# A change to a kernel

A Trainium2 kernel in Tile. Each change is traced through the code before it is run; then its result is given, and at the end why.

## The inputs

From the reference program:

~~~python
D_MODEL = 1024
BATCH = 1
SEQ = 2048
DEPTH = 1
EPS = 1e-6
N_HEADS_ATT = 8
N_KV_HEADS = 2
HEAD_DIM_ATT = 64
GROUP_SIZE = N_HEADS_ATT // N_KV_HEADS
WINDOW = 128
BLOCK = 128
N_HEADS_M = 4
HEAD_DIM_M = 128
CHUNK = 128
CONV_WIDTH = 3
ATT_Q = N_HEADS_ATT * HEAD_DIM_ATT
ATT_KV = N_KV_HEADS * HEAD_DIM_ATT
M_W = N_HEADS_M * HEAD_DIM_M
MIX_WIDTH = ATT_Q + M_W
N_GATES = 4 * N_HEADS_M
IN_SIZES = [ATT_Q, ATT_KV, ATT_KV, M_W, M_W, M_W, M_W, N_GATES]
IN_COLS = int(sum(IN_SIZES))
IN_SPLITS = [int(s) for s in np.cumsum(IN_SIZES)[:-1]]
D_FF = ((8 * D_MODEL // 3 + 255) // 256) * 256
N_MOD = 6
kernel_name = "hymba_style_attn_mlstm_encoder_layer"
_drawn_inputs = setup_inputs
def setup_inputs(seed: int = 0) -> dict:
    key = jax.random.key(seed)
    ks = jax.random.split(key, 20)
    nrm = lambda k, shape, scale: jax.random.normal(k, shape, jnp.float32) * scale
    gain = lambda k, shape: 1.0 + 0.02 * jax.random.normal(k, shape, jnp.float32)
    fb = jnp.linspace(3.0, 6.0, N_HEADS_M, dtype=jnp.float32)
    b_gates = jnp.concatenate([
        nrm(ks[8], (DEPTH, N_HEADS_M), 0.1),
        fb + nrm(ks[9], (DEPTH, N_HEADS_M), 0.1),
        nrm(ks[10], (DEPTH, N_HEADS_M), 0.1),
        fb + nrm(ks[11], (DEPTH, N_HEADS_M), 0.1),
    ], axis=-1)
    return {
        "x": nrm(ks[0], (BATCH, SEQ, D_MODEL), 1.0),
        "c": nrm(ks[1], (BATCH, D_MODEL), 1.0),
        "w_mod": nrm(ks[2], (DEPTH, D_MODEL, N_MOD * D_MODEL), D_MODEL ** -0.5),
        "b_mod": nrm(ks[3], (DEPTH, N_MOD * D_MODEL), 0.02),
        "g_norm1": gain(ks[4], (DEPTH, D_MODEL)),
        "w_in": nrm(ks[5], (DEPTH, D_MODEL, IN_COLS), D_MODEL ** -0.5),
        "conv_w": nrm(ks[6], (DEPTH, CONV_WIDTH, 2 * M_W), CONV_WIDTH ** -0.5),
        "conv_b": nrm(ks[7], (DEPTH, 2 * M_W), 0.02),
        "b_gates": b_gates,
        "sink": nrm(ks[12], (DEPTH, N_HEADS_ATT), 0.5),
        "g_attn_out": gain(ks[13], (DEPTH, ATT_Q)),
        "g_mlstm_out": gain(ks[14], (DEPTH, M_W)),
        "w_out": nrm(ks[15], (DEPTH, MIX_WIDTH, D_MODEL), MIX_WIDTH ** -0.5),
        "g_norm2": gain(ks[16], (DEPTH, D_MODEL)),
        "w_ffn_in": nrm(ks[17], (DEPTH, D_MODEL, 2 * D_FF), D_MODEL ** -0.5),
        "w_ffn_out": nrm(ks[18], (DEPTH, D_FF, D_MODEL), D_FF ** -0.5),
        "g_final": gain(ks[19], (D_MODEL,)),
    }
def setup_inputs(seed=0):
    import zlib
    import numpy as np
    out = dict(_drawn_inputs(seed))
    spreads = {}
    factors = {'g_norm1': 6.535,
     'conv_b': 200.0,
     'sink': 8.0,
     'g_attn_out': 63.798,
     'g_mlstm_out': 100.645,
     'g_norm2': 13.715,
     'g_final': 22.283}
    for name, (base, spread) in spreads.items():
        noise = np.random.default_rng([zlib.crc32(name.encode()), seed]).standard_normal(out[name].shape)
        drawn = base * np.exp(spread * noise) if base else spread * noise
        out[name] = __import__('jax').numpy.asarray(drawn.astype(out[name].dtype))
    for name, factor in factors.items():
        out[name] = (out[name] * factor).astype(out[name].dtype)
    return out
~~~

## The kernel

This version passes the check below. Parts that the changes do not touch are left out, as marked.

~~~python
import math
from collections import deque
from contextlib import ExitStack
from itertools import chain, islice
import concourse.bass as bass
import concourse.tile as tile
from concourse import mybir
from concourse.masks import make_identity
from concourse._compat import with_exitstack
F32 = mybir.dt.float32
F32R = mybir.dt.float32r
BF16 = mybir.dt.bfloat16
I32 = mybir.dt.int32
AF = mybir.ActivationFunctionType
ALU = mybir.AluOpType
MUL, ADD, SUB, MAX, MIN = ALU.mult, ALU.add, ALU.subtract, ALU.max, ALU.min
PSUM = bass.MemoryType.PSUM
DRAM = bass.MemoryType.DRAM
P = 128
T = 2048
D = 1024
KT = D // P
NT = T // P
NB = T // 512
DFF = 2816
HA, KV, HD = 8, 2, 64
HM = 4
EPS = 1e-6
NEG = -1e30
C_QA, C_KA, C_VA, C_QM, C_KM, C_VM, C_OM, C_G = 0, 512, 640, 768, 1280, 1792, 2304, 2816
@with_exitstack
def hybrid_layer_kernel(
    ctx: ExitStack, tc: tile.TileContext,
    x, c, w_mod, b_mod, g_norm1, w_in, conv_w, conv_b, b_gates, sink,
    g_attn_out, g_mlstm_out, w_out, g_norm2, w_ffn_in, w_ffn_out, g_final, out,
):
    nc = tc.nc
# ... lines 38 to 77 left out
    def rsqrt(pl, v, n, d, tag, bufs=2):
        vv, hh, yi, a = (pl.tile([P, n], dt, tag=tag + i, name=tag + i, bufs=bufs)
# ... lines 80 to 87 left out
        for _ in range(3):
# ... lines 89 to 92 left out
    fill = deque()
    soon = []
    def put_soon(k, f, *args):
        soon.append([k, f, args])
    def beat(k=1):
# ... lines 98 to 101 left out
        for _, f, args in sorted(due, key=lambda e: e[0]):
            f(*args)
    def pull(n=1):
        while n > 0:
            if not fill:
                n -= 1
                beat()
            elif next(fill[0], None) is None:
                fill.popleft()
            else:
                n -= 1
                beat()
    def finish_fill(g):
        while any(f is g for f in fill):
            pull()
    def split(src, hi, lo):
        act.activation(hi, src, AF.Copy)
        dve.tensor_tensor(lo, src, hi.bitcast(F32), SUB)
    xs, s2s = ExitStack(), ExitStack()
    hp = ctx.enter_context(tc.tile_pool(name="big", bufs=1, side="left"))
    def big(i, name, shape=(P, 2, 512), dt=F32R):
        return hp.tile(list(shape), dt, tag=f"big{i}", name=name)
    class Kt:
        def __init__(self, n, name):
            self.t = [[big(8 * n + 4 * z + i, name) for i in range(4)] for z in range(2)]
# ... lines 127 to 129 left out
    def squares(pl, xt):
        ssq = pl.tile([P, 4], F32, tag="ssq", name="ssq")
        for i in range(4):
            square(pl, xt, i, ssq)
        return ssq
    def square(pl, xt, i, ssq):
        jk = pl.tile([P, D], BF16, tag="junk", name="junk", bufs=1)
# ... lines 137 to 148 left out
    def turned_split(pl, xt, k, gs, shift, dst):
        t = pl.tile([P, 512], F32, tag="ntmp", name="ntmp", bufs=2)
# ... lines 151 to 153 left out
    wm_slots = deque(range(8, 16))
    def load_mod(m, z):
        r = []
        for k in range(0, KT, 2):
            w = big(wm_slots[0], "wmod", (P, 2, 512), F32)
            wm_slots.rotate(-1)
            sp.dma_start(w, w_mod[k * P:(k + 2) * P, m * D + z * 512:m * D + (z + 1) * 512]
                         .rearrange("(k p) c -> p k c", p=P))
            r.append(w)
        return r
    def mod_sum(pl, m, z, ws_, n_pe):
        acc = pl.tile([P, 512], F32, tag="macc", name="macc")
# ... lines 166 to 172 left out
        if n_pe:
# ... lines 174 to 177 left out
            row = pl.tile([1, 512], F32, tag="mrow", name="mrow", bufs=1)
# ... lines 179 to 192 left out
    wslots = deque()
    def cols_steps(c0):
        pl, i = wslots[0]
        wslots.rotate(-1)
        r = pl.tile([P, D], F32, tag="wraw", name="wraw", bufs=1)
# ... lines 198 to 200 left out
        hi = pl.tile([P, D], F32R, tag=f"w{i}h", name="whi", bufs=1)
        lo = pl.tile([P, D], F32R, tag=f"w{i}l", name="wlo", bufs=1)
        act.activation(hi, r, AF.Copy)
        for u in range(4):
            q = slice(u * 256, (u + 1) * 256)
            pool.tensor_tensor(lo[:, q], r[:, q], hi[:, q].bitcast(F32), SUB)
            yield v(hi), v(lo)
    def proj_cols(c0):
        *_, w = cols_steps(c0)
        return w
    ready, coming = deque(), deque()
    def next_cols():
        w = ready.popleft()
        if coming and not ready:
            g = cols_steps(coming.popleft())
            put_soon(6, next, g)
            for u in range(3):
                put_soon(40 + 5 * u, next, g)
            put_soon(55, lambda: ready.append(next(g)))
        return w
    maskb = cp.tile([P, 2, P], F32, name="maskb")
    s1 = xs.enter_context(tc.tile_pool(name="sx", bufs=2, side="left", reuse_waits="tile"))
    with tc.tile_pool(name="sw", bufs=2, side="right", reuse_waits="tile") as sw:
# ... lines 224 to 227 left out
        c8 = s1.tile([8, P], F32, name="c8", bufs=1)
        rows = [s1.tile([n, P], F32, name="rows", bufs=1) for n in (N_A, N_B)]
# ... lines 230 to 232 left out
        def load_x(n):
            r = []
            for i in range(4):
                t = (big(20 + 4 * n + i, "xt", (P, D), F32) if n in (1, 2) else
                     s1.tile([P, D], F32, tag="x4", name="xt", bufs=4))
                sp.dma_start(t, x[(4 * n + i) * P:(4 * n + i + 1) * P, :])
                r.append(t)
# ... lines 240 to 244 left out
        cc8 = s1.tile([P, KT], F32, name="cc8", bufs=1)
        th = s1.tile([P, KT], F32, name="th", bufs=1)
# ... lines 247 to 268 left out
        def load_nat(z):
            w4 = w_in[z * 512:(z + 1) * 512].rearrange("(k p) c -> p k c", p=P)
            r = [big(16 + 4 * z, "wnr", (P, 4, 144), F32)] + [big(17 + 4 * z + i, "wnr", (P, 2, 512), F32) for i in range(2)]
# ... lines 272 to 288 left out
        def norm1(n, xt):
            hT.append(Kt(n, f"hT{n}"))
            if n > 1:
                scaled(xt, rsqrt(s1, ssq2 if n == 2 else squares(s1, xt), 4, D, "rs"))
            yield True
            for k in range(KT):
                turned_split(s1, xt, k, gs1, mod[:, 0, :], hT[n])
                yield True
        wrow = deque(["big24", "big25", "big26", "big27"])
        def mod_row(m):
            for z in range(2):
                acc = sw.tile([P, 512], F32, tag="macc", name="macc", bufs=1)
                if m == 2:
                    br = s1.tile([1, 512], F32, tag="mrow", name="brow", bufs=1)
                    sp.dma_start(br, b_mod[:, m * D + z * 512:m * D + (z + 1) * 512])
                for k in range(0, KT, 2):
                    w = (hp if "b" in wrow[0] else sw if "m" in wrow[0] else wp).tile([P, 2, 512], F32, tag=wrow[0], name="wmod", bufs=1)
                    wrow.rotate(-1)
# ... lines 307 to 314 left out
                lo = sw.tile([P, 512], F32R, tag="maccl", name="maccl", bufs=1)
                split(acc, hi, lo)
# ... lines 317 to 319 left out
                pe.matmul(ps, ones_r, lo, start=False, stop=True)
# ... lines 321 to 341 left out
        wn.append(load_nat(1))
# ... lines 343 to 346 left out
        hT.append(Kt(0, "hT0"))
        ms = {m: mod_sum(s1, m, 0, wm[m, 0], 4 * m) for m in (1, 0)}
# ... lines 349 to 354 left out
        def turn(k):
            t = s1.tile([P, 512], F32, tag="ntmp", name="ntmp", bufs=2)
# ... lines 357 to 361 left out
        def prods(k, tiles):
            for i in tiles:
                deque(nat_mm(0, i, *ops[i], (k,)), 0)
# ... lines 365 to 376 left out
        ssq = squares(s1, x0)
        r = rsqrt(s1, ssq, 4, D, "rs")
        next(ms[1])
        scaled(x0, r, True)
        next(ms[0])
        next(ms[1])
# ... lines 383 to 385 left out
        next(ms[0])
        next(ms[1])
        small_lo(0)
        nat_lo(0)
        next(ms[0])
# ... lines 391 to 394 left out
        acc = [s1.tile([P, 512], F32, tag="macc", name="macc") for _ in range(2)]
# ... lines 396 to 416 left out
        ssq1, ssq2 = (s1.tile([P, 4], F32, tag="ssq", name="ssq") for _ in range(2))
        for i in range(3):
            square(s1, xts[1], i, ssq1)
# ... lines 420 to 436 left out
        square(s1, xts[1], 3, ssq1)
# ... lines 438 to 443 left out
        r1 = rsqrt(s1, ssq1, 4, D, "rs")
# ... lines 445 to 450 left out
        for i in range(4):
            square(s1, xts[2], i, ssq2)
# ... lines 453 to 457 left out
        for n in range(NB):
            if n + 1 < NB:
                nrm = norm1(n + 1, xts[n + 1])
                next(nrm)
            if n == 0:
                xts.append(load_x(3))
# ... lines 464 to 467 left out
            for i in range(4):
# ... lines 469 to 479 left out
                for j, _ in enumerate(nat_mm(n, i, pa, pv, range(6 if tt < 3 else 0, KT))):
                    if ev and j % ev == ev - 1:
                        next(nrm, None)
                if tt == 8:
                    deque(nrm, 0)
                    wrow = deque(["w1h", "w1l", "wm0", "wm1"])
                    xs.close()
                    wp = ctx.enter_context(tc.tile_pool(name="w", bufs=1, side="left", reuse_waits="tile"))
                    wslots.extend([(wp, 0), (wp, 1)])
                    vecs = chain.from_iterable(mod_row(m) for m in (3, 4))
# ... lines 490 to 498 left out
                if tt < 9 or tt % 2 == 0:
                    next(vecs, None)
                sp.dma_start(vst_d[tt * P:(tt + 1) * P], vs.bitcast(F32))
                sp.dma_start(vaug_d[tt * P:(tt + 1) * P], va)
        deque(vecs, 0)
        dve.scalar_tensor_tensor(gs2, mod[:, 4, :], 1.0, cols[:, O_G2:O_G2 + KT], ADD, MUL)
    s2 = s2s.enter_context(tc.tile_pool(name="s2", bufs=2, side="right", reuse_waits="tile"))
# ... lines 506 to 512 left out
    def conv_tile(j, h):
# ... lines 514 to 526 left out
        for n in range(NB):
            ps = bank("g", "gps")
            yield from proj_mm(ps, w, n)
# ... lines 530 to 540 left out
    def qk_att(pl, tags, j):
        w = next_cols()
        for n in range(NB):
            ps = bank("g", "gps")
            yield from proj_mm(ps, w, n)
            ts = slice(n * 512, (n + 1) * 512)
            if tags is None:
                t = pl.tile([P, 2, 512], F32R, tag="mamm"[n % 2 * 2:][:2], name="qhl")
                hi, lo = t[:, 0], t[:, 1]
            else:
                hi = pl.tile([P, 512], F32R, tag=tags[0][0], name="qhi", bufs=tags[0][1])
                lo = pl.tile([P, 512], F32R, tag=tags[1][0], name="qlo", bufs=tags[1][1])
            s = 0.125 if j < 4 else 1.0
            act.activation(hi, ps, AF.Copy, scale=s)
            put_soon(6, dve.scalar_tensor_tensor, lo, ps, s, hi.bitcast(F32), MUL, SUB)
            at = 8
            for i in range(2):
                rs = slice(i * 64, (i + 1) * 64)
                for y, t in enumerate((hi, lo)):
                    for z in range(1 if j < 4 else 2):
                        o = qst_d[2 * j + i, y * 64:(y + 1) * 64, ts] if j < 4 else kst_d[i, y, z * 64:(z + 1) * 64, ts]
                        at += 2
                        put_soon(at, sp.dma_start, o, t[rs].bitcast(F32))
    oslots = deque()
    def o_tiles(heads, blocks, ws_):
        if not ws_:
            ws_.extend(proj_cols(C_OM + h * P) for h in heads)
        for n in blocks:
            for h, w in zip(heads, ws_):
                ps = bank("g", "gps")
# ... lines 571 to 577 stand in the diff
    def tick():
        due = [f for k, f in later if k <= 0]
        later[:] = [[k - 1, f] for k, f in later if k > 0]
        for f in due:
            f()
    def load_v(h, n):
        va = s2.tile([P, 4, 129], F32, tag="mv", name="mv", bufs=2)
        sp.dma_start(va, vaug_d[n * 512:(n + 1) * 512, h, :].rearrange("(c p) d -> p c d", p=P))
        return va
    def load_qk(h, j, n):
        t = s2.tile([P, 512], F32, tag="mqk", name="mqk", bufs=4)
        sp.dma_start(t, qk_d[j, h, n])
        return t
    def load_last(h):
        return {NB - 1: (load_qk(h, 1, NB - 1), load_v(h, NB - 1))}
    def mlstm(h, nb, nf, last):
        DS = float(128 ** -0.5)
        row = lambda d, cc: d * 64 + h * NT + cc
        cb = s2.tile([P, NT, 129], F32, tag="cb", name="cb", bufs=1)
        eTv = eT.rearrange("p (d r) -> p d r", d=2)
        def load_bc(cc):
            bc = s2.tile([P, 4, P], F32, tag="bc", name="bc", bufs=3)
            sp.dma_start(bc.rearrange("p j t -> p (j t)"), bc_d[h, cc].rearrange("j t -> (j t)").partition_broadcast(P))
            return bc
        kns = {}
        def k_chunk(k_c, va_c, d, cc):
            kn = kns.get(cc)
            if kn is None:
                tp = bank("a", "ktp")
                pe.transpose(tp[:, :P], k_c, ident)
# ... lines 608 to 626 left out
        todo = deque()
        blk.update(last)
        for cc in list(range(NT - 1, 0, -1)) + [0, 0, 0]:
# ... lines 630 to 639 left out
            if cc:
                todo.append((cc, *k_chunk(blk[n][0][:, i * P:(i + 1) * P], blk[n][1][:, i, :], 1, cc)))
                pull(nb - nb // 2)
            if len(todo) > 2 or (todo and not cc):
# ... lines 644 to 650 left out
                pull(nb // 2)
# ... lines 652 to 685 left out
        def products(cc, sc, qs, va_c):
            n, i = divmod(cc, 4)
            num = bank("c", "num").rearrange("p (d w) -> p d w", d=2)
            for d in range(2):
# ... lines 690 to 693 left out
                pull(1)
# ... lines 695 to 705 left out
            if i == 3:
                put_soon(8, scaled_rows, hst, ssq)
                later.append([10 if n == NB - 1 and h + 1 < HM else 5, lambda: store(n, hst)])
# ... lines 709 to 711 left out
        def store(n, hst):
# ... lines 713 to 715 left out
            og = s2.tile([P, 512], F32, tag="og", name="og", bufs=1)
            act.activation(og, tp, AF.Copy, scale=gml[:, h:h + 1])
            put_soon(4, sp.dma_start, mxm_d[n, :, :, h], og.rearrange("p (c t) -> p c t", c=4))
        for cc in range(NT + 1):
# ... lines 720 to 723 left out
            if cc < NT:
                new, kv = scores(cc)
                pull(4)
                if kv:
                    state(cc, kv)
            pull(nf - 6)
# ... lines 730 to 744 left out
    class Unit:
# ... lines 746 to 751 left out
        def score(self, g):
# ... lines 753 to 761 left out
            self.p.append(p)
# ... lines 763 to 774 left out
        def transpose(self, i):
# ... lines 776 to 781 left out
            lo = s3.tile([P, 512], F32R, tag="aptl", name="aptl", bufs=3)
            split(tp, hi, lo)
            self.pt.append((hi, lo))
        def values(self, i):
# ... lines 786 to 789 left out
            hi, lo = self.pt[i]
            pe.matmul(self.o, self.v[:, i, :], hi, start=(i == 0), stop=False)
            pe.matmul(self.o, self.v[:, i, :], lo, start=False, stop=(i == self.nk - 1))
            if i == self.nk - 1:
                t = s3.tile([64, 512], F32, tag="at", name="at")
# ... lines 795 to 800 left out
    def gt(name, w=1):
        t = gbig[:, next(free), :P]
# ... lines 803 to 900 left out
    def w_out_gate(c_):
        gb = (wp.tile([P, 2, 256], F32, tag="oth", name="gb", bufs=1) if c_ else
              s2.tile([P, 2, 256], F32, tag="og", name="gb", bufs=1))
# ... lines 904 to 906 left out
    def w_out_ops():
        at_ = [(c_, k) for c_ in range(2) for k in range(4)]
        ready, gb = deque([w_out_load(*at_[0])]), [w_out_gate(0)]
        ready.append(w_out_load(*at_[1]))
        gb.append(w_out_gate(1))
        out_ = ()
        for n, (c_, k) in enumerate(at_):
# ... lines 914 to 924 left out
            if 0 < n < len(at_) - 1:
                ready.append(w_out_load(*at_[n + 1]))
# ... lines 927 to 942 left out
    due = [0, next(steps[1])]
# ... lines 944 to 951 left out
    for i in range(2 * 96 + 60):
        for j, g in enumerate(steps):
            while due[j] <= i:
                due[j] = next(g)
        if i == 150:
            t = s2.tile([P, 512], F32, tag="og", name="mqk", bufs=1)
# ... lines 958 to 961 left out
        pull(1)
# ... lines 963 to 966 left out
    def o_first():
        yield from o_tiles((0,), range(NB), [next_cols()])
    fill.append(o_first())
    oslots.append((wp, "oth"))
# ... lines 971 to 975 left out
    for _ in range(6):
        tick()
        pull(5)
# ... lines 979 to 984 left out
    m1 = m1s.enter_context(tc.tile_pool(name="m1", bufs=1, side="right", reuse_waits="tile"))
    s3 = s3s.enter_context(tc.tile_pool(name="s3", bufs=2, side="right", reuse_waits="tile"))
# ... lines 987 to 999 left out
    second = [qk_att(m1, None, j) for j in (3,)]
# ... lines 1001 to 1007 left out
    def start_wo(u):
        hl = [[big(4 * u + 2 * z + i, "wo") for i in range(2)] for z in range(2)]
        wo.append(hl)
        for i in range(2):
            sp.dma_start(hl[1][i].bitcast(F32), wo_d[u, 2 * i:2 * i + 2].rearrange("k p t -> p k t"))
    def finish_wo(u):
        for hi, lo in zip(*wo[u]):
            act.activation(hi, lo.bitcast(F32), AF.Copy)
            dve.tensor_tensor(lo, lo.bitcast(F32), hi.bitcast(F32), SUB)
    class Pair:
        def __init__(self, p):
            self.tt = TO[2 * p]
            self.pl = m1 if p % 2 else mx if p else w0
            self.ops, self.order = {}, deque((0, 1, 4, 3, 2, 5, 6) if p else range(7))
        def load_a(self):
            self.a = self.pl.tile([P, 2, 4, P], F32, tag="ma", name="ma", bufs=1)
            sp.dma_start(self.a.rearrange("p i k t -> p (i k) t"),
                         mxa_d.rearrange("n (k p) t -> (n k) p t", p=P)[4 * self.tt:4 * self.tt + 8].rearrange("a p t -> p a t"))
        def load_m(self):
            self.m = self.pl.tile([P, 2, 4, P], F32, tag="mm", name="mm", bufs=1)
            sp.dma_start(self.m, mxm_d[self.tt // 4, :, self.tt % 4:self.tt % 4 + 2])
        def load_gate(self):
            self.og = wp.tile([P, 2, 4, P], F32, tag="wraw", name="og", bufs=1)
            sp.dma_start(self.og, og_d[self.tt // 4, :, self.tt % 4:self.tt % 4 + 2])
        def square(self, i, sq):
            act.activation(sq, self.a[:, i], AF.Square)
            pool.tensor_tensor(sq[:, 0:2], sq[:, 0:2], sq[:, 2:4], ADD)
            pool.tensor_tensor(sq[:, 0], sq[:, 0], sq[:, 1], ADD)
        def diagonal(self, r, dg):
            self.dg = dg
            for i in range(2):
                dve.tensor_scalar(dg[:, i], ident, r[:, i:i + 1], None, MUL)
        def scale(self):
            rb = bank("c", "arb")[:, :256].rearrange("p (i t) -> p i t", i=2)
            for i in range(2):
                pe.matmul(rb[:, i], ones, self.dg[:, i], start=True, stop=True)
            self.a11, self.a21, self.a12, self.a22 = (t[:, i].rearrange("p k t -> p (k t)") for t in (self.a, self.m) for i in range(2))
            self.s2 = None
            for k in range(4):
                dve.scalar_tensor_tensor(self.a[:, :, k], self.a[:, :, k], cols[:, O_GA + k:O_GA + k + 1], rb, MUL, MUL)
        def gate(self):
            dve.scalar_tensor_tensor(self.m, self.og, 1.0, self.m, ADD, MUL)
        def sums(self, s2_):
            self.s2 = s2_
            pool.tensor_tensor(self.a21, self.a11, self.a21, SUB)
            pool.tensor_tensor(s2_, self.a22, self.a21, SUB)
        def s1(self):
            pool.tensor_tensor(self.a11, self.s2, self.a11, ADD)
        def s4(self):
            pool.tensor_tensor(self.a12, self.a12, self.s2, SUB)
        def hi(self):
            u = self.u = self.order.popleft()
            self.f = (self.a11, self.a12, self.s2, self.a11, self.a21, self.a12, self.a22)[u]
            self.ops[u] = mring_tile(("mA11", "mA12", "mS2", "mS1", "mS3", "mS4", "mA22")[u])
            act.activation(self.ops[u][:, 0, :], self.f, AF.Copy)
        def lo(self):
            t = self.ops[self.u]
            dve.tensor_tensor(t[:, 1, :], self.f, t[:, 0, :].bitcast(F32), SUB)
        def both(self):
            self.hi()
            self.lo()
    def columns(ps, i, sq):
        pe.matmul(ps[:, i:i + 1], sq[:, 0], ones[:, 0:1], start=True, stop=True)
    w0s = ExitStack()
    w0 = w0s.enter_context(tc.tile_pool(name="w0", bufs=1, side="left", reuse_waits="tile"))
    def first_pair(cur):
        cur.load_a()
        cur.load_m()
        cur.t = t = w0.tile([P, 4, P], F32, name="ms0")
        yield True
        for i in range(2):
            for k in (0, 2):
                yield True
                act.activation(t[:, 0:2], cur.a[:, i, k:k + 2], AF.Square)
                f, g = (t[:, 0], t[:, 1]) if k == 0 else (t[:, 2 + i], t[:, 0])
                dve.tensor_tensor(t[:, 2 + i], f, g, ADD)
                if k:
                    dve.tensor_tensor(t[:, 2 + i], t[:, 2 + i], t[:, 1], ADD)
        while lasts[0] in fill:
            yield True
        for u in range(2):
            start_wo(u)
        cur.load_gate()
        yield True
        yield True
        cur.gate()
        nx2.load_gate()
    nxt, nx2 = Pair(0), Pair(1)
    chain0 = first_pair(nxt)
    order = [(bi, kv) for kv in range(KV) for bi in range(NT)]
    ahead = deque(att_loads(*o) for o in order[:2])
    pull(36)
    u1 = u2 = None
    for s_ in range(len(order) + 2):
        if s_ + 2 == NT:
            for g in second:
                finish_fill(g)
            beat(1 << 20)
        u0 = None
        if s_ < len(order):
            u0 = Unit(*ahead.popleft())
        for g in range(4):
            if u0:
                u0.score(g)
            pull(1)
            if u2 and g < 3:
                u2.values(g)
        if s_ + 2 < len(order):
            ahead.append(att_loads(*order[s_ + 2]))
        if u0:
            u0.normalize(s_ in (0, len(order) - 1))
        pull(1)
        for i in range(3):
            if u1:
                u1.transpose(i)
            pull(1 if i == 0 or i == 2 and s_ % 2 else 2)
        u2, u1 = u1, u0
        if s_ > 20:
            next(chain0, None)
        if s_ == 25:
            nx2.load_a()
            nx2.load_m()
    assert next(chain0, None) is None and len(wo) == 2
    finish_wo(0)
    finish_wo(1)
    s3s.close()
# ... lines 1134 to 1140 stand in the diff
        return pl.tile([P, 2, 512], F32R, tag=tag, name=name, bufs=1)
    def load_xr(tt):
        xr = mx.tile([P, D], F32, tag="xr", name="xr", bufs=5)
        sp.dma_start(xr, x[tt * P:(tt + 1) * P, :])
        return xr
    def ms2():
        return mx.tile([P, 512], F32, tag="ms2", name="ms2", bufs=1)
    def diag():
        return mx.tile([P, 2, P], F32, tag="dg", name="dg")
    def out_proj(pr, xr, after):
        M0, M1 = slice(0, 512), slice(512, 1024)
        b1, b2, b5 = bank("g", "ops"), bank("c", "ops"), bank("a", "ops")
        for u, (ps, first, i, m) in enumerate(((b1, True, 0, M0), (b2, True, 0, M0), (b1, False, 0, M1), (b5, True, 1, M1),
                                               (b1, False, 1, M1), (b5, False, 0, M1), (b1, False, 1, M0))):
            w, (hi, lo) = pr.ops[u], wo[u]
            for k in range(4):
                ks = slice(k * P, (k + 1) * P)
                mm3(ps, w[:, 0, ks], w[:, 1, ks], hi[k // 2][:, k % 2, :], lo[k // 2][:, k % 2, :],
                    first and k == 0, k == 3, True)
                if k == 3:
                    dve.tensor_tensor(xr[i][:, m], xr[i][:, m], ps, ADD)
                    if u > 4:
                        i = u - 5
                        sp.dma_start(x1_d[(pr.tt + i) * P:(pr.tt + i + 1) * P, :], xr[i])
                    after(u)
                yield True
    rest = ExitStack()
    rest.enter_context(tc.manual_schedule(engines={getattr(mybir.EngineType, e) for e in ("DVE", "Activation", "Pool", "SP")}))
    w1 = w0s.enter_context(tc.tile_pool(name="w1", bufs=2, side="left", reuse_waits="tile"))
    nx3 = Pair(2)
    xr = [load_xr(nxt.tt)]
# ... lines 1172 to 1178 stand in the diff
    for i in range(2):
        columns(ps, 2 + i, sq[:, i])
    r = rsqrt(w0, ps[:, :4], 4, 512, "ar", 1)
    nxt.diagonal(r[:, 0:2], nxt.t[:, 0:2])
    nx2.diagonal(r[:, 2:4], diag())
# ... lines 1184 to 1190 stand in the diff
    nxt.both()
    nxt.s1()
    nxt.s4()
    nx2.gate()
    pull(12)
    nx2.scale()
    pull(12)
    finish_wo(2)
    finish_fill(lasts[2])
    for u in (4, 5):
        start_wo(u)
    xr.append(load_xr(nxt.tt + 1))
# ... lines 1203 to 1214 stand in the diff
    start_wo(6)
    OPS = ("B11", "B21", "T2", "T1", "T3", "B22", "T4")
    class Rows:
        def __init__(self, p, xr):
            self.xr, self.z, self.cs = xr, p // 2, slice(p % 2 * 256, p % 2 * 256 + 256)
            self.ssq = xd.tile([P, 2], F32, tag="ssq", name="ssq")
            self.t, self.n = [], 0
        def square(self, i):
            jk = xd.tile([P, D], BF16, tag="junk", name="junk", bufs=1)
            act.activation(jk, self.xr[i], AF.Square, accum_out=self.ssq[:, i:i + 1])
        def scale(self, r):
            for i in range(2):
                act.activation(self.xr[i], self.xr[i], AF.Copy, scale=r[:, i:i + 1])
        def new(self):
            return xd.tile([P, 512], F32, tag="n2", name="n2", bufs=9)
        def ops(self, u, k):
            return hop_d[0, OPS.index(u), k:k + 2, :, self.cs].rearrange("k p t -> p k t")
        def put(self, u, k, t):
            sp.dma_start(self.ops(u, k), t.rearrange("p (k t) -> p k t", k=2))
        def turn(self, k):
            t = self.new()
            ps = bank("bd"[self.n % 2], "trn")
            self.n += 1
            for j in range(4):
                pe.transpose(ps[:, j * P:(j + 1) * P], self.xr[j % 2][:, (k + j // 2) * P:(k + j // 2 + 1) * P], ident)
            for j in range(2):
                act.activation(t[:, j * 256:j * 256 + 256], ps[:, j * 256:j * 256 + 256], AF.Identity,
                               bias=mod[:, 3, k + j:k + j + 1], scale=gs2[:, k + j:k + j + 1])
            return t
        def step(self, i):
            if self.z == 0:
                if i in (16, 18, 20, 22):
                    self.t.append(self.turn(i - 16))
# ... lines 1248 to 1251 left out
            if i == 8:
                for g in (0, 2):
                    for u in ("B11", "B21"):
                        t = self.new()
                        sp.dma_start(t.rearrange("p (k t) -> p k t", k=2), self.ops(u, g))
                        self.t.append(t)
# ... lines 1258 to 1262 left out
            if i in (20, 25):
                g = 2 * (i > 20)
                b11, b12, b22 = self.t[g], self.b12, self.b22
                t3 = wp.tile([P, 512], F32, tag="oth", name="n3", bufs=1) if g else self.new()
# ... lines 1267 to 1269 left out
                t4 = self.t[g + 1]
                self.done = [("B22", g, b22), ("T3", g, t3), ("T1", g, b12), ("T2", g, b11)]
                if g:
                    put_off.append(lambda: pool.tensor_tensor(t4, t4, b11, SUB))
                    put_off.append(lambda: self.put("T4", g, t4))
                else:
                    pool.tensor_tensor(t4, t4, b11, SUB)
                    self.done.append(("T4", g, t4))
# ... lines 1278 to 1280 left out
    def norm2(hh, z, tags, lead):
        n = BO[2 * hh + z]
        xt = [pools["ff"].tile([P, D], F32, tag="xt", name="x1t", bufs=4) for _ in range(4)]
# ... lines 1284 to 1287 left out
        for _ in range(lead):
# ... lines 1289 to 1306 left out
        else:
            for k in range(4):
                b11, b21, b12, b22, t3 = (new() for _ in range(5))
# ... lines 1310 to 1324 left out
    def refill_ops(hh):
        hls = []
        def start(u):
            hls.append([[big(4 * u + 2 * z + i, OPS[u]) for i in range(2)] for z in range(2)])
            for i in range(2):
                sp.dma_start(hls[u][1][i].bitcast(F32), hop_d[hh, u, 2 * i:2 * i + 2].rearrange("k p t -> p k t"))
        def finish(u):
            for hi, lo in zip(*hls[u]):
                act.activation(hi, lo.bitcast(F32), AF.Copy)
                dve.tensor_tensor(lo, lo.bitcast(F32), hi.bitcast(F32), SUB)
        return hls, finish, start
    ring = deque([("big", f"big{i}") for i in range(28, 32)] + [("w", f"w{i}{z}") for i in (1, 0) for z in "hl"]
                 + [("xp", f"r{i}") for i in range(4)])
    pools = {"w": wp, "big": hp}
    def ring_tile(name, shape=(P, 2, 512)):
        pl, tag = ring[0]
        ring.rotate(-1)
        return pools[pl].tile(list(shape), F32R, tag=tag, name=name, bufs=1)
    def load_raw(j):
        v = lambda t: t.rearrange("p (k c) -> p k c", c=P)
        g = wp.tile([P, D], F32, tag="wraw", name="graw", bufs=1)
        a21 = wp.tile([P, 512], F32, tag="oth", name="A21", bufs=1)
        cg, cu = (slice(o + j * P, o + (j + 1) * P) for o in (0, DFF))
        sp.dma_start(v(g), w_ffn_in[:, cg].rearrange("(k p) c -> p k c", p=P))
        sp.dma_start(v(a21), w_ffn_in[0:512, cu].rearrange("(k p) c -> p k c", p=P))
        return (g, a21) if "ff" not in pools and j else (g, a21, load_a22(j))
    def load_a22(j):
        a22 = (pools["ff"].tile([P, 512], F32, tag="tm", name="A22r", bufs=2) if "ff" in pools else
               xd.tile([P, 512], F32, tag="n2", name="A22r", bufs=9))
        sp.dma_start(a22.rearrange("p (k c) -> p k c", c=P),
                     w_ffn_in[512:1024, DFF + j * P:DFF + (j + 1) * P].rearrange("(k p) c -> p k c", p=P))
        return a22
    def weights(raw, early=False, add=pool):
        g, a21, a22 = raw
        a11, a12 = g[:, :512], g[:, 512:]
        ws_ = {}
        def part(n, f):
            t = ws_[n] = ring_tile(n)
            act.activation(t[:, 0, :], f, AF.Copy)
            dve.tensor_tensor(t[:, 1, :], f, t[:, 0, :].bitcast(F32), SUB)
        f1, f2 = (xd.tile([P, 512], F32, tag="n2", name="sf", bufs=9) if early else
                  pools["ff"].tile([P, 512], F32, tag="sf", name="sf", bufs=2) for _ in range(2))
        add.tensor_tensor(f1, a21, a22, ADD)
        add.tensor_tensor(f2, f1, a11, SUB)
        part("A11", a11)
        yield True
        part("A12", a12)
        add.tensor_tensor(a21, a11, a21, SUB)
        yield True
        add.tensor_tensor(a12, a12, f2, SUB)
        part("S2", f2)
        yield True
        part("S1", f1)
        yield True
        part("S3", a21)
        yield True
        part("S4", a12)
        yield True
        part("A22", a22)
        yield [ws_[n] for n in ("A11", "A12", "S2", "S1", "S3", "S4", "A22")]
    NPR, KH, raws, put_off = NT // 2, DFF // P // 2, [], []
    xds = ExitStack()
    HI, LO = (5, 12, 17, 19, 21, 23, 25), (5, 13, 18, 20, 22, 24, 26)
    FIRST = (1, 2, 5, 8, 16, 20, 24)
    rows = None
    for p in range(NPR):
        cur, nxt, nx2, xr0 = nxt, nx2, nx3, xr
        prev, rows, at = rows, None, 8 + int(bool(put_off)) if p else 17
        after = lambda u: None
        if p == NPR - 1:
            hop, finish_op, refill = refill_ops(0)
            def after(u):
                if u == 6:
                    raws.append(load_raw(KH))
                refill(u)
                if u > 2:
                    finish_op(u - 3)
            first_w = weights(first_raw, True)
        fill.append(out_proj(cur, xr0, after))
        for i in range(28):
            if i == 0 and p:
                xr0.append(load_xr(cur.tt + 1))
            if i == 0 and nx2:
                nx2.load_m()
            if i == 12 and nx2:
                nx2.load_gate()
            if i == 9 and nxt:
                xr = [load_xr(nxt.tt)]
            if i == 19:
                nx3 = Pair(p + 3) if p + 3 < NPR else None
                if nx3:
                    nx3.load_a()
            if i == 8 and p == NPR - 2:
                first_raw = load_raw(0)
            pull(1)
            if p == 0:
                if i in (4, 14):
                    for hi, lo in zip(*wo[5 + i // 14]):
                        act.activation(hi, lo.bitcast(F32), AF.Copy)
                if i in (6, 16):
                    for hi, lo in zip(*wo[5 + i // 16]):
                        dve.tensor_tensor(lo, lo.bitcast(F32), hi.bitcast(F32), SUB)
                if i in (1, 8, 10):
                    cur.both()
                if i == 20:
                    w0s.close()
                    xd = xds.enter_context(tc.tile_pool(name="xd", bufs=2, side="left", reuse_waits="tile"))
            if nx2:
                if i == (1 if p else 9):
                    sq = ([xd.tile([P, 512], F32, tag="n2", name="msq", bufs=9).rearrange("p (k t) -> p k t", k=4) for _ in range(2)]
                          if p else [sq[:, j] for j in range(2)])
                    for j in range(2):
                        nx2.square(j, sq[j])
                if i == at:
                    ps = bank("a", "aps")
                    for j in range(2):
                        columns(ps, j, sq[j])
            if put_off and i in (0, 5):
                put_off.pop(0)()
            if prev and i == 2:
                prev.square(1)
            if nxt and p and i == 1:
                nxt.scale()
            if nxt and i in HI[0 if p else 2:]:
                nxt.hi()
            if nxt and i in LO[0 if p else 2:]:
                nxt.lo()
            if nx2 and i == at + 1:
                parts = [(ps[:, :2], 2, 512)] + ([(prev.ssq, 2, D)] if prev else [])
                r = rsqrt(mx, parts, 2 * len(parts), None, f"ar{len(parts)}")
                nx2.diagonal(r, diag())
# ... lines 1456 to 1466 stand in the diff
                    prev.scale(r[:, 2:4])
                prev.step(i)
            if p < 4 and i == 25:
                rows = Rows(p, xr0)
                rows.square(0)
            if p == NPR - 1 and i in FIRST:
                nxt_w = next(first_w)
        while fill:
            pull()
    xds.close()
    mxs.close()
    m1s.close()
    xp = ctx.enter_context(tc.tile_pool(name="xp", bufs=2, side="left", reuse_waits="tile"))
    with tc.tile_pool(name="ff", bufs=1, side="right", reuse_waits="tile") as ff:
        NJ = DFF // P
        def ot(name, shape=(P, 512), dt=F32):
            return ff.tile(list(shape), dt, tag="ot", name=name, bufs=6)
        AOP = {o: i for i, o in enumerate(("A11", "A12", "S4", "A22", "S1", "S2", "S3"))}
        kept = {}
        late = []
        def stores():
            for d, t in late:
                sp.dma_start(d, t)
            late.clear()
        def pair(hh, j, ws_, hop, after=lambda u: None, then=lambda u: None, turn=False):
            add = dve if turn else pool
            def prod(u, ps, first=False):
                w, (hi, lo) = ws_[u], hop[u]
                for k in range(4):
                    ks = slice(k * P, (k + 1) * P)
                    mm3(ps, w[:, 0, ks], w[:, 1, ks], hi[k // 2][:, k % 2, :], lo[k // 2][:, k % 2, :],
                        first and k == 0, k == 3, True)
                after(u)
            def store(o, t):
                late.append((a_d[AOP[o], j % KH, :, hh, :], t))
# ... lines 1502 to 1506 left out
            s1_ = ot("s1")
# ... lines 1508 to 1548 left out
            (a11, a21), (a12, a22) = kept[0], kept[1]
            s1_, s2_, s4_ = (a21, a11, u2) if half else (a21, g0, a12)
            add.tensor_tensor(s1_, a21, a22, ADD)
            store("S1", s1_)
            add.tensor_tensor(s2_, s1_, a11, SUB)
            store("S2", s2_)
            add.tensor_tensor(s4_, a12, s2_, SUB)
# ... lines 1556 to 1559 left out
        def gate2():
            row = lambda n, dt=F32: ff.tile([P, D], dt, tag="xt", name=n, bufs=4)
            wr, acc, br = [row("wmod") for _ in range(2)], row("macc"), row("brow")
# ... lines 1563 to 1575 left out
            hi, lo = row("macch", F32R), row("maccl", F32R)
            split(acc, hi, lo)
            yield True
            for z in range(2):
                ps, zs = bank("bd"[z], "modrow"), slice(z * 512, (z + 1) * 512)
                pe.matmul(ps, ones_r, hi[:, zs], start=True, stop=False)
                pe.matmul(ps, ones_r, lo[:, zs], start=False, stop=True)
# ... lines 1583 to 1585 left out
        norms = deque([norm2(1, 0, "bd", 4), norm2(1, 1, "bd", 1)])
# ... lines 1587 to 1589 left out
        wseq = deque(JO[2:] + JO[-2::-1])
        raw, more_w = (*raws[0], load_a22(KH)), None
        for n, (hh, j) in enumerate(units[:-1]):
# ... lines 1593 to 1598 left out
            def beside(u):
# ... lines 1600 to 1612 left out
                for _ in range(STEPS[u]):
                    nxt_w = next(more_w)
                if wseq and u == 6 and n != NJ - 2:
                    raw = load_raw(wseq.popleft())
                if n > 1 and u in (1, 3, 5) and norms and next(norms[0], None) is None:
                    norms.popleft()
                if n > NJ and u == 1:
                    next(gate, None)
# ... lines 1621 to 1623 left out
        aring = deque([("w", f"w{i}{z}") for i in (1, 0) for z in "hl"] + [("xp", f"r{i}") for i in range(4)])
        wring = deque([("big", f"big{i}") for i in (29, 30, 31, 28)])
        def from_ring(rg, name, shape):
            pl, tag = rg[0]
            rg.rotate(-1)
            return pools[pl].tile(list(shape), F32R, tag=tag, name=name, bufs=4 if tag == "xt" else 1)
# ... lines 1630 to 1646 left out
        def load_w2(b, k):
            if b < 2:
                if k < 2:
                    t = xp.tile([P, 512], F32, tag="n2", name="w2n", bufs=5)
                else:
                    if b == 0:
                        W2[2][k, "x"] = big(k, "w2x", dt=F32)
                    t = W2[2][k, "x"][:, b, :]
            elif k == NJ // 2 - 1:
                t = wp.tile([P, 512], F32, tag="oth", name="w2o", bufs=1)
            else:
                if k % 2 == 0:
                    W2[2][k // 2, "y"] = big(KH + k // 2, "w2y", dt=F32)
# ... lines 1660 to 1689 left out
        g2h = wp.tile([P, D], F32, tag="wraw", name="g2h", bufs=1)
        early, raw_, todo_ = [], [], iter(range(KH))
        def split_early():
            k = next(todo_)
            early.append((split_a(*raw_[k]), op_w("A11", k)))
        def first_operands(u):
            if u in (1, 3, 5):
                raw_.append(raw_a("A11", len(raw_)))
# ... lines 1698 to 1705 left out
        raw_.append(raw_a("A11", 0))
# ... lines 1707 to 1714 left out
        def load_gfb():
            for m in range(2):
                gfb.append(ff.tile([P, 512], F32, tag="sf", name="gfb", bufs=2))
# ... lines 1718 to 1720 left out
        def x1_row(tt, slot):
            t = big(slot, "x1r", (P, D), F32)
            sp.dma_start(t, x1_d[tt * P:(tt + 1) * P, :])
            return t
        def root(v0, v1):
# ... lines 1726 to 1731 left out
            for _ in range(3):
# ... lines 1733 to 1750 left out
        sq0 = [xp.tile([P, 2], F32, tag="fssq0", name="fssq0", bufs=8) for _ in range(8)]
# ... lines 1752 to 1758 left out
        def evac(u, i, ps):
            if u == "A11":
                ra.append(big(16 + i, "ra", (P, D), F32))
            if u == "S3":
                rb.append(big(24 + i, "rb", (P, D), F32) if i < 4 else ff.tile([P, D], F32, tag="xt", name="rb", bufs=4))
# ... lines 1764 to 1782 left out
        for u in ("A11", "S2", "S3", "A22", "S1", "S4", "A12"):
# ... lines 1784 to 1786 left out
            if u == "A12":
                wring.extend([("big", f"big{i}") for i in range(11, 16)])
# ... lines 1789 to 1792 left out
            for k in range(KH - KL):
                a, w = early.pop(0) if early else operands(u, k)
                if u == "A11":
                    if k and k + 3 < KH:
                        raw_.append(raw_a("A11", k + 3))
# ... lines 1798 to 1811 left out
            if u == "A12":
                aring.extendleft([("ff", "xt")] * 2 + [("big", f"big{i}") for i in (1, 0, 27, 26, 25, 24)])
# ... lines 1814 to 1824 left out
def kernel(**inputs):
    import numpy as _np
    import concourse.bacc as _bacc
    import concourse.tile as _tile
    from concourse import mybir as _mybir
    from concourse.bass_utils import run_bass_kernel_spmd as _run
    nc = _bacc.Bacc("TRN2", target_bir_lowering=False, num_devices=1, dynamic_dma_scratch_size=1024)
    arrays, args = {}, []
    for name in _INS:
        a = _np.ascontiguousarray(inputs[name])
        arrays[f"in_{name}_dram"] = a
        args.append(nc.dram_tensor(f"in_{name}_dram", a.shape, _mybir.dt.from_np(a.dtype), kind="ExternalInput").ap())
    for i, (shape, dtype) in enumerate(_OUTS):
        dt = _mybir.dt.from_np(_np.dtype(dtype))
        args.append(nc.dram_tensor(f"out_{i}_dram", shape, dt, kind="ExternalOutput").ap())
# ... lines 1840 to 1844 left out
~~~

## The check

Each version is built for the chip and then run in the instruction-level simulator with its race detector on. The run must end, and the outputs must be finite and agree with the reference within bounds. A version can fail by a data race, a semaphore race, a deadlock, NaN or inf, wrong values, a read of memory that it has not written, or a refusal by the build. The simulator fills memory that was never written with NaN and refuses most reads of bytes that still belong to an earlier tile. Tile gives a tile its slot at its first write; tiles of one tag take their slots in the order in which the code first writes them, while other ready work may be reordered; a deadlock over slots is found when the kernel is built.

## Change 1, to the kernel above

~~~diff
--- before.py
+++ after.py
@@ -1,7 +1,7 @@
 import math
 from collections import deque
 from contextlib import ExitStack
-from itertools import chain, islice
+from itertools import chain, cycle, islice
 import concourse.bass as bass
 import concourse.tile as tile
 from concourse import mybir
@@ -571,7 +571,8 @@
                 yield from proj_mm(ps, w, n)
                 pl, tag = oslots[0]
                 oslots.rotate(-1)
-                t = pl.tile([P, 512], F32, tag=tag, name="oth", bufs=1)
+                t = pl.tile([P, 512] if tag == "oth" else [P, 2, 512], F32, tag=tag, name="oth", bufs=1)
+                t = t if tag == "oth" else t[:, 0]
                 act.activation(t, ps, AF.Tanh, scale=0.5)
                 (act if heads == (0,) and n > 0 else sp).dma_start(og_d[n, :, :, h], t.rearrange("p (c t) -> p c t", c=4))
     later = []
@@ -1132,12 +1133,11 @@
     finish_wo(1)
     s3s.close()
     mx = mxs.enter_context(tc.tile_pool(name="mx", bufs=2, side="right", reuse_waits="tile"))
-    mring = deque([(mx, "m0"), (mx, "m1")] + [(wp, f"w{i}{z}") for i in (1, 0) for z in "hl"]
-                  + [(hp, f"big{i}") for i in range(28, 32)])
-    oslots.append((mx, "ms2"))
+    slots = [(mx, "m0"), (mx, "m1")] + [(wp, f"w{i}{z}") for i in (1, 0) for z in "hl"] + [(hp, f"big{i}") for i in range(28, 32)]
+    mring = chain(slots, cycle(slots[i] for i in (0, 1, 3, 4, 6, 7, 8, 2, 5, 9)))
+    oslots.append((mx, "mm"))
     def mring_tile(name):
-        pl, tag = mring[0]
-        mring.rotate(-1)
+        pl, tag = next(mring)
         return pl.tile([P, 2, 512], F32R, tag=tag, name=name, bufs=1)
     def load_xr(tt):
         xr = mx.tile([P, D], F32, tag="xr", name="xr", bufs=5)
@@ -1172,7 +1172,7 @@
     sq = w1.tile([P, 2, 4, P], F32, tag="msq", name="msq", bufs=1)
     for i in range(2):
         nx2.square(i, sq[:, i])
-    pull(6)
+    pull(8)
     ps = bank("a", "aps")
     for i in range(2):
         pe.matmul(ps[:, i:i + 1], nxt.t[:, 2 + i], ones[:, 0:1], start=True, stop=True)
@@ -1184,7 +1184,7 @@
     finish_fill(lasts[1])
     for u in (2, 3):
         start_wo(u)
-    pull(8)
+    pull(11)
     nxt.scale()
     nxt.sums(nxt.t.rearrange("p k t -> p (k t)"))
     nxt.both()
@@ -1203,12 +1203,15 @@
     nx3.load_a()
     nx2.hi()
     nx2.lo()
+    nx2.sums(ms2())
+    nx2.s1()
     finish_wo(3)
     pull(26)
     for _ in range(2):
         nxt.both()
     nx2.hi()
     nx2.lo()
+    nx2.s4()
     finish_wo(4)
     while fill:
         pull()
@@ -1456,11 +1459,11 @@
             if nxt:
                 if i == 11 and p:
                     nxt.gate()
-                if i == (12 if p else 0):
+                if i == 12 and p:
                     nxt.sums(ms2())
-                if i == (15 if p else 3):
+                if i == 15 and p:
                     nxt.s1()
-                if i == (16 if p else 5):
+                if i == 16 and p:
                     nxt.s4()
             if prev:
                 if i == 11:
~~~

### Trace

1. The hunks in order.
 - Import: `cycle` is added.
 - `o_tiles`: any tag other than `"oth"` gets a `[P, 2, 512]` tile, of which `t[:, 0]` is used.
 - Ring: `mring` changes from a rotating deque of ten slots to `chain(slots, cycle(...))` with order (0, 1, 3, 4, 6, 7, 8, 2, 5, 9). The o slot `(mx, "ms2")` becomes `(mx, "mm")`.
 - `pull(6)` becomes `pull(8)`, and `pull(8)` becomes `pull(11)`.
 - Setup: `nx2.sums(ms2())`, `nx2.s1()` and `nx2.s4()` are added.
 - Main loop: the p = 0 calls of `sums`, `s1` and `s4` are dropped.

2. The o slot. Does `(mx, "mm")` collide with pair 2, whose pool is `mx`? Its `load_m` first writes "mm" at p = 0, i = 0, after `while fill: pull()` has drained every o tile. The shapes `[P, 2, 512]` and `[P, 2, 4, P]` are both 4 KiB per partition. `act.activation(t, ps, AF.Tanh, scale=0.5)` writes `t[:, 0]`, and the DMA reads that same half. "ms2" had to be freed because `nx2.sums(ms2())` now runs while the fill is still active. This closes. Other entries of `oslots` are in lines left out.

3. The moved arithmetic of pair 1. `nx2.scale()` stands earlier and sets `a11` to `a22`, and `nx2.gate()` precedes it.
 - The first `nx2.hi()/lo()` takes u = 0 and reads `a11`. Then `sums` turns `a21` into a11 - a21 and writes s2, and `s1` overwrites `a11` after both readers.
 - The second `nx2.hi()/lo()` takes u = 1 and reads `a12`. Then `s4` overwrites `a12`.
 - Later hi calls, in order 4, 3, 2, 5, 6, read a21, a11 (S1), s2, a12 (S4) and a22, each already formed.
 
 The values equal those of the old order. The Pool operands are all SBUF tiles, so the Trainium skill's PSUM page, which bars GpSimd from PSUM, raises nothing. "ms2" is next written at p = 1, i = 12. Its readers, pair 1's `s4` and its u = 2 hi and lo at p = 0, i = 21 and 22, are traced earlier. This closes.

4. The slots by index: 0 m0, 1 m1, 2 w1h, 3 w1l, 4 w0h, 5 w0l, 6 big28, 7 big29, 8 big30, 9 big31. Every use is a `hi()`, numbered here in code order.
 - Setup: `nxt.both()` twice gives #0 p0u0 and #1 p0u1. `nx2.hi()` gives #2 p1u0. Two `nxt.both()` give #3 p0u2 and #4 p0u3. `nx2.hi()` gives #5 p1u1.
 - p = 0: `cur.both()` at i = 1, 8, 10 gives #6, #7, #8, which are p0u4, u5, u6. `HI[2:]` = 17, 19, 21, 23, 25 gives #9 to #13, which are p1u4, u3, u2, u5, u6.
 - p ≥ 1: all seven of HI. Pair 2 is #14 to #20, and pair 7 is #49 to #55.
 
 The total is 56 = 8 × 7, which agrees.

5. Reuse inside the ring. `out_proj` yields after each k and one `pull(1)` runs per i, so product u is traced at i = 4u to 4u + 3.
 - First reuses: #10 takes m0 (p0u0, read by i = 3) at i = 19. #11 takes m1 (p0u1). #12 takes w1l (#3, p0u2, read by 11) at i = 23. #13 takes w0h (#4, p0u3, read by 15) at i = 25.
 - Pair 2 at p = 1: #14 to #16 take big28 to big30, which held p0u4 to p0u6, all read. #17 takes w1h (#2, p1u0, read by 3) at i = 19. #18 takes w0l (#5, p1u1, read by 7) at 21. #19 takes big31 (#9, p1u4, read by 19) at 23. #20 takes m0 (#10, p1u3, read by 15) at 25.
 - From there each slot recurs at distance 10. The first three tiles of a pair land on the last three of the pair two before. The other four land on the previous pair's u = 0, 1, 4, 3 at i = 19, 21, 23, 25, which were read by i = 3, 7, 19, 15.
 
 This closes inside the ring, and it does what the permutation seems meant for: it skips w1h and w0l while pair 1 still holds them.

6. Does anything else use these tags? `ring` in `ring_tile` begins big28, big29, big30, big31, w1h, w1l, w0h, w0l. `first_w = weights(first_raw, True)` draws from it at p = NPR - 1 = 7, at `FIRST` = (1, 2, 5, 8, 16, 20, 24). So A11 → big28 at i = 1, A12 → big29 at i = 2, S2 → big30 at 5, S1 → big31 at 8, S3 → w1h at 16, S4 → w1l at 20, A22 → w0h at 24.

7. Where does pair 7 lie? Its u order is 0, 1, 4, 3, 2, 5, 6 at #49 to #55, which are cycle positions 9, 0, 1, 2, 3, 4, 5.
 - Old rotation: big31, m0, m1, w1h, w1l, w0h, w0l. Then big28 to big30 are free. big31 is u0, read by i = 3 and taken at 8. w1h is u3, read by 15 and taken at 16. w1l is u2, read by 11 and taken at 20. w0h is u5, read by 23 and taken at 24. All fit, which also confirms the count.
 - New cycle: u0 big31, u1 m0, u4 m1, u3 w1l, u2 w0h, **u5 big28, u6 big29**.
 
 So at i = 1 `act.activation(t[:, 0, :], f, AF.Copy)` of A11 must wait for big28, which p7u5 holds until its matmuls of i = 20 to 23. A12 at i = 2 wants big29, which p7u6 holds until i = 27.

8. Is that only a stall, or a cycle? `rest.enter_context(tc.manual_schedule(engines=...))` covers DVE, Activation, Pool and SP. No printed line closes `rest` before or inside the loop, so those queues keep written order by the sense of the call.
 - The DVE line of the same part, `dve.tensor_tensor(t[:, 1, :], f, t[:, 0, :].bitcast(F32), SUB)`, is written at i = 1 and waits for that activation.
 - DVE's next evacuation, `dve.tensor_tensor(xr[i][:, m], xr[i][:, m], ps, ADD)` for u = 0, is written at i = 3, behind it.
 - u = 2 accumulates into the same `b1` (`(b1, False, 0, M1)`), so its matmuls must follow that read. Likewise u = 5 goes into `b5` after the add of u = 3 at i = 15, also behind on DVE.
 - The matmuls of u = 5 therefore wait for DVE, DVE waits for Act, and Act waits for big28, which is released only after the matmuls of u = 5.
 
 The circle is closed. The Trainium skill's PSUM and TensorE pages give ScalarE and VectorE strict FIFO queues, so nothing on the chip would step round it.

9. Could the old first-round stall be the same kind of thing and harmless? The old #12 (p1u5, i = 23 of p = 0) took w1h from p1u0, whose readers are traced at p = 1. Those are the first product into a new bank "g" tile, so they did not obviously need the blocked DVE work. In step 8 the awaited matmuls do need it, since u = 5 is an accumulation onto a bank that DVE must read first.

10. The remaining edits. `pull(8)` and `pull(11)` only move fill work earlier, and `finish_fill` and `while fill` still drain it. The import serves `cycle`. Both close.

11. Weighing. Steps 2, 3 and 5 hold. Step 8 is met on every schedule that keeps Act and DVE in written order. It is a slot cycle, which the build detects; a race or stale read is not expected, because Tile makes the write wait. The one doubt is whether the manual schedule could let DVE pass the blocked subtract. The forecast is a deadlock over big28 in the last pair's iteration.

Verdict before the run: it deadlocks (chance of passing: 9 in 100).

### Result

The version deadlocked.

~~~text
DeadlockException: Deadlock detected!
Tile A11_11702 (needed by I-11703, InstActivation from kernel.py::1366) is waiting for a slot of tag 'big28' of pool 'big' (bufs=1); all of that tag's slots are held by mS4_11667.
Tile T2_11763 (needed by I-11765, InstDMACopy from kernel.py::1333) is waiting for a slot of tag 'big10' of pool 'big' (bufs=1); all of that tag's slots are held by wo_10126.
If the tiles on a line above must be live at the same time, raise bufs= for their tag or give some of them another tag.
  line 1843, in kernel: with _tile.TileContext(nc) as tc:
~~~

## Trying a fix

Steps 7 and 8 found this: `A11` wants `big28`, held by `mS4`, pair 7's u = 5. `T2`, waiting on `wo` in `big10`, follows from the blocked u = 2. A repair must end the permutation after one round.

~~~diff
--- before.py
+++ after.py
@@ -1135,5 +1135,5 @@
     mx = mxs.enter_context(tc.tile_pool(name="mx", bufs=2, side="right", reuse_waits="tile"))
     slots = [(mx, "m0"), (mx, "m1")] + [(wp, f"w{i}{z}") for i in (1, 0) for z in "hl"] + [(hp, f"big{i}") for i in range(28, 32)]
-    mring = chain(slots, cycle(slots[i] for i in (0, 1, 3, 4, 6, 7, 8, 2, 5, 9)))
+    mring = chain(slots, (slots[i] for i in (0, 1, 3, 4, 2, 5, 6, 7, 8, 9)), cycle(slots))
     oslots.append((mx, "mm"))
     def mring_tile(name):
~~~

Uses #10 to #13 still skip w1h and w0l. #14 takes w1h at i = 5, after its reads by 3; #15 takes w0l at 12, after 7. From #20 the plain order returns: #22 takes w1h at 12, after 3, and #25 w0l at 21, after 7. Pair 7 then holds big31, m0, m1, w1h, w1l, w0h, w0l, leaving big28 to big30 free. The remaining risk is a hidden fault in the moved sums. Chance of passing: 86 in 100.

The patched version passed the check.

The run confirms that the one-round permutation removes the slot cycle, which is found at the build; the version then passed in the simulator and was not run on a chip. It cures the fault and keeps the skip of w1h and w0l at #10 to #13; it orders #14 to #18 differently from the change and uses the plain rotation from #20 on. "A repair must end the permutation after one round" is too strong: the kernel above, without the moved sums, passed with a plain rotation throughout. The moved sums were not tested alone.

## Why change 1 failed

The deciding rule comes from the code and the message: a one-slot tag is claimed in written order, and on an engine that keeps written order, as Activation and DVE do here, a write that waits for it blocks whatever stands behind it in that engine's queue. It becomes a cycle when the holder's last readers need that blocked work. Before the change the plain rotation kept pair 7's last two operands off `big28` and `big29`, which `first_w` draws first, so those two were already free.

On a chip. The build stops while the instructions are being ordered, so no program exists and nothing reaches a chip.

The trace in hindsight. The forecast was right, by the real cause. Steps 7 and 8 decided it, and both hold.

Recounted: 56 uses, distance 10 from #20 on, product u at i = 4u to 4u + 3, seven `FIRST` trips. Two slips change nothing: step 3's list of the readers of `"ms2"` omits pair 1's `s1`, which also reads it before p = 1, and step 2 overlooks that another entry of `oslots` is printed, `oslots.append((wp, "oth"))`.

The T2 line was not foreseen, but it agrees with step 8, which has PE blocked at u = 2. Step 8 rested on the sense of `tc.manual_schedule`, whose body is not printed. The result settles that DVE did not pass the blocked subtract to free the slot. Step 9's reason why the old first-round stall was harmless is partly a guess; the passing kernel shows only that no cycle closed there. The patched version keeps that stall out by skipping w1h at use #12.

To carry over. When a rotating list of one-slot tags is reordered, recount the last users' tags against the next ring that draws from the same tags. Then ask whether the in-order queue of the blocked write, or of an instruction that waits for it, also carries work that the holder's readers need.
